# Two mixed recurrence and attention layers with dense and mixture-of-experts feed-forward

A Trainium2 kernel in Tile, and a series of changes to it. Each change is traced through the code, then its result is given.

The expert stage walks eight experts in the order of `KIND`, where a large expert holds 128 tokens and a small one packs the high and low parts of 64 tokens into 128 columns. For each of seven hidden blocks, `gate_up` for the next block is traced before `down` for the current one, while `run_ahead` keeps a few split weight pieces ready. TensorE does the products into PSUM, ScalarE and VectorE make the high and low parts, and the sync queue brings most of the weights. Side generators (`dispatch`, `combine`, the routing hook) are stepped between products, and `tick` fires deferred callbacks after each piece. Tile derives the semaphores and slots, while `in_order(mark)` keeps PE, Activation and DVE instructions in traced order.

## The inputs

The reference program's inputs, by name, type and shape:

~~~text
x: float32 [1, 256, 1024]
norm_mix_0: float32 [1024]
w_in_0: float32 [1024, 2208]
shift_mu_0: float32 [1792]
rw_w0_0: float32 [512]
rw_w2_0: float32 [64, 512]
rw_a0_0: float32 [512]
rw_a2_0: float32 [64, 512]
rw_g2_0: float32 [128, 512]
rw_kk_0: float32 [512]
rw_ka_0: float32 [512]
rw_rk_0: float32 [8, 64]
rw_lnx_g_0: float32 [512]
rw_lnx_b_0: float32 [512]
mla_qnorm_0: float32 [256]
mla_wuq_0: float32 [256, 768]
mla_kvnorm_0: float32 [128]
mla_wukv_0: float32 [128, 1024]
w_out_0: float32 [1024, 1024]
norm_ffn_0: float32 [1024]
ffn_wg_0: float32 [1024, 2816]
ffn_wu_0: float32 [1024, 2816]
ffn_wd_0: float32 [2816, 1024]
norm_mix_1: float32 [1024]
w_in_1: float32 [1024, 3080]
fox_bf_1: float32 [8]
w_out_1: float32 [1024, 1024]
norm_ffn_1: float32 [1024]
router_1: float32 [1024, 8]
moe_wg_1: float32 [8, 1024, 3584]
moe_wu_1: float32 [8, 1024, 3584]
moe_wd_1: float32 [8, 3584, 1024]
final_norm: float32 [1024]
~~~

## The kernel

This version passes the check below. Parts that the changes do not touch are left out, as marked.

~~~python
import math
from contextlib import ExitStack, contextmanager
import numpy as np
import concourse.bass as bass
import concourse.tile as tile
from concourse import mybir
from concourse.bass import ds
F32 = mybir.dt.float32
F32R = mybir.dt.float32r
BF = mybir.dt.bfloat16
I32 = mybir.dt.int32
I16 = mybir.dt.int16
U8 = mybir.dt.uint8
AF = mybir.ActivationFunctionType
OP = mybir.AluOpType
AX = mybir.AxisListType
PSUM = bass.MemoryType.PSUM
S = 256
D = 1024
NH = 8
DFF = 2816
NFB = DFF // 128
NE = 8
DE = 3584
NFC = DE // 512
CDEC = -math.exp(-0.5)
NEG = -1.0e30
NWRAW = 6
NRAW2 = 7
NRAW3 = 1
NRAW0 = 4
AHEAD = 2
PRE = 2
PLACE = (0, 4, 1, 5, 2, 6, 3, 7)
KIND = "LSLSLSLS"
NLARGE = 4
def _consts():
    p = np.arange(128)
# ... lines 39 to 48 left out
    def rope(dim):
        inv = (f(10000.0) ** (-np.arange(0, dim, 2, dtype=f) / f(dim))).astype(f)
        ang = np.arange(S, dtype=f)[:, None] * inv[None, :]
        co, si = np.cos(ang), np.sin(ang)
        r = np.concatenate([co, co, -si, si], 1).reshape(2, 128, 2 * dim)
        return np.ascontiguousarray(r.transpose(1, 0, 2).reshape(128, 4 * dim)).astype(f)
# ... lines 55 to 63 left out
    d["iota"] = np.broadcast_to(np.arange(128, dtype=f) - 1024.0, (128, 128)).astype(f)
    k = {"fold": np.concatenate([np.eye(64), np.eye(64)]).astype(f),
         "place": np.broadcast_to(np.array(PLACE, f), (128, 8)).copy(),
         "number": np.broadcast_to(e.astype(f), (128, 8)).copy()}
    return c, d, k, np.concatenate(msk, 1)
_CST, _CSL, _CSK, _MSK = _consts()
def _offsets(c):
    r, o = {}, 0
    for k, v in c.items():
        r[k] = (o, v.shape[1])
        o += v.shape[1]
    return r, o
_COFF, NCST = _offsets(_CST)
_LOFF, NCSL = _offsets(_CSL)
_KOFF, NCSK = _offsets(_CSK)
_VOFF = {}
# ... lines 80 to 83 left out
NVEC = _o
def build(tc, I, out, dbg=None, upto=99):
    with ExitStack() as es:
        _build(tc, tc.nc, es, I, out, dbg or {}, upto)
def _build(tc, nc, es, I, out, dbg, upto):
    const = es.enter_context(tc.tile_pool(name="const", bufs=1))
    wraw = es.enter_context(tc.tile_pool(name="wraw", bufs=NWRAW))
    whl = es.enter_context(tc.tile_pool(name="whl", bufs=3))
    small = es.enter_context(tc.tile_pool(name="small", bufs=2))
    def left(stack, name, bufs):
        return stack.enter_context(tc.tile_pool(name=name, bufs=bufs, reuse_waits="tile"))
    def right(stack, name, bufs):
        return stack.enter_context(tc.tile_pool(name=name, bufs=bufs, side="right", reuse_waits="tile"))
    big = {}
    def set_big(stack, bufs):
        big[0] = left(stack, "big", bufs)
    def b4(shape, name, dt=F32):
        return big[0].tile(shape, dt, name=name, tag="b4")
    banks = {}
    def set_banks(stack, **counts):
        banks.clear()
        for t, n in counts.items():
            banks[t] = stack.enter_context(tc.tile_pool(name="ps_" + t, bufs=n, space=PSUM, reuse_waits="tile"))
    def ps(shape, name, tag="ps"):
        return banks[tag].tile(shape, F32, name=name, tag=tag)
    @contextmanager
    def in_order(start=None):
        traced = nc.cur_bb.bb.instructions
        start = len(traced) if start is None else start
        yield
        prev = {}
        for i in traced[start:]:
            if i.engine in (mybir.EngineType.PE, mybir.EngineType.Activation, mybir.EngineType.DVE):
                if i.engine in prev:
                    tc.add_manual_dep(i, prev[i.engine], mybir.DependencyInfo(
                        mybir.DependencyClass.NoSync, mybir.DependencyReason.DATA), reason="in order")
                prev[i.engine] = i.name
    def dump(name, ap):
        if name in dbg:
            nc.sync.dma_start(dbg[name], ap)
    def load_pieces(src, n, piece, mid=None):
        raws = []
        for j in range(0, n, piece):
            raw = wraw.tile([128, 1024], F32, name="raw", tag="raw")
            w = min(piece, n - j)
            nc.sync.dma_start(raw[:, :w], src[:, j:j + w])
            raws.append(raw[:, :w])
            if len(raws) == 2 and mid is not None:
                mid()
        return raws
    def stream(src, n, piece=1024):
        raws = load_pieces(src, n, piece)
        def split(i):
            return split_raw(raws[i])
        return split
    def split_raw(raw):
        w = raw.shape[-1]
        hi = whl.tile([128, 1024], F32R, name="whi", tag="whi")
        lo = whl.tile([128, 1024], F32R, name="wlo", tag="wlo")
        split_to(hi[:, :w], lo[:, :w], raw)
        return hi[:, :w], lo[:, :w]
    def split_to(hi, lo, src):
        nc.scalar.copy(out=hi, in_=src)
        nc.vector.tensor_tensor(out=lo, in0=src, in1=hi.bitcast(F32), op=OP.subtract)
    def mm3(o, a, b, start, stop):
        nc.tensor.matmul(o, lhsT=a[0], rhs=b[0], start=start, stop=False)
        nc.tensor.matmul(o, lhsT=a[1], rhs=b[0], start=False, stop=False)
        nc.tensor.matmul(o, lhsT=a[0], rhs=b[1], start=False, stop=stop)
    h = const.tile([128, 2, D], F32, name="h")
    xv = I["x"].rearrange("(t p) d -> p t d", p=128)
    nc.sync.dma_start(h[:, 0], xv[:, 0])
    ident = const.tile([128, 128], F32, name="ident")
    csk = const.tile([128, NCSK], F32, name="csk")
    before = ExitStack()
    es.enter_context(before)
    bconst = before.enter_context(tc.tile_pool(name="bconst", bufs=1))
    vec = bconst.tile([128, NVEC], F32, name="vec")
    csl = bconst.tile([128, NCSL], F32, name="csl")
    def gain(k, n=D, t=None, o=0, eng=None):
        g = t if t is not None else b4([128, D], "gain")
        src = I[k]
        (eng or nc.gpsimd).dma_start(g[:, o:o + n],
                                     bass.AP(tensor=src.tensor, offset=src.offset, ap=[[0, 128], [1, n]]))
        return g
    def C(k):
        for offs, t in ((_COFF, cst), (_LOFF, csl), (_KOFF, csk)):
            if k in offs:
                o, n = offs[k]
                return t[:, o:o + n]
    def V(k, j):
        o, n = _VOFF[k]
        return vec[:, o + j:o + j + 1]
    pair_ = const.tile([128, 2], F32, name="eps")
    eps, dummy = pair_[:, 0:1], pair_[:, 1:2]
    nc.vector.memset(eps, 1e-6)
    def preload(func, after=None):
        after = eps if after is None else after.bitcast(F32)
        nc.scalar.activation(dummy, after, func, bias=eps, scale=0.0)
    preload(AF.Sqrt)
    rw = const.tile([128, 8, NE], F32, name="router")
    nc.gpsimd.dma_start(rw, I["router"].rearrange("(k p) e -> p k e", p=128))
    trib, onesb = (const.tile([128, 128], BF, name=n) for n in ("trib", "onesb"))
    iota = const.tile([128, 128], I16, name="iota")
    identb, causb = (bconst.tile([128, 128], BF, name=n) for n in ("identb", "causb"))
    def late_consts(pool):
        nc.sync.dma_start(csl, I["csl"])
        nc.sync.dma_start(csk, I["csk"])
        t = pool.tile([128, 6, 64], F32, name="T")
# ... lines 192 to 198 left out
    class Blocks:
        def __init__(self, n, name, alloc):
            self.t = [(alloc([128, 4, S], name + "h", F32R), alloc([128, 4, S], name + "l", F32R))
                      for _ in range(-(-n // 4))]
        def __call__(self, k, s=slice(None)):
            hi, lo = self.t[k // 4]
            return hi[:, k % 4, s], lo[:, k % 4, s]
        def four(self, q, s=slice(None)):
            hi, lo = self.t[q]
            return hi[:, :, s], lo[:, :, s]
    def tok(tb):
        return slice(tb * 128, (tb + 1) * 128)
# ... lines 211 to 218 left out
    def rstd(tb, junk, mid=None):
        ss = small.tile([128, 2], F32, name="ss", bufs=4)
        for q in range(2):
            o = junk[:, half[q % (junk.shape[-1] // 512)]]
            nc.scalar.activation(o, h[:, tb, half[q]], AF.Square, accum_out=ss[:, q:q + 1])
        if mid is not None:
            mid()
        nc.vector.tensor_scalar(ss[:, 0:1], ss[:, 0:1], 1.0 / D, 1e-6, op0=OP.mult, op1=OP.add)
        rs = small.tile([128, 1], F32, name="rs", bufs=4)
        nc.scalar.activation(rs, ss[:, 1:2], AF.Sqrt, bias=ss[:, 0:1], scale=1.0 / D)
        if mid is None:
            nc.vector.reciprocal(rs, rs)
        return rs
    class Norm:
        def __init__(self, g, t, alloc=None):
            self.g, self.t = g, t
            self.u = alloc and Blocks(8, "u", alloc)
        def rstd(self, tb):
            self.rs = rstd(tb, self.t[tb])
        def scale(self, tb, q):
            c = half[q]
            nc.vector.scalar_tensor_tensor(self.t[tb][:, c], h[:, tb, c], self.rs, self.g[:, c],
                                           op0=OP.mult, op1=OP.mult)
        def transpose(self, tb, q, tag="ps"):
            pt = ps([128, 4, 128], "pt", tag)
            for k in range(4):
                kb = 4 * q + k
                nc.tensor.transpose(pt[:, k, :], self.t[tb][:, kb * 128:(kb + 1) * 128], ident)
            return pt
        def block(self, tb, q, tag="ps"):
            hi, lo = self.u.four(q, tok(tb))
            split_to(hi, lo, self.transpose(tb, q, tag))
    class First:
        def __init__(self, src, n, help_, mid=None):
            self.n, self.w, self.help = n, {}, help_
            self.raws = load_pieces(src, 8 * n, 2 * n, mid)
        def split(self, i):
            raw, n = self.raws[i], self.n
            hi = whl.tile([128, 1024], F32R, name="whi", tag="whi")[:, :2 * n]
            lo = whl.tile([128, 1024], F32R, name="wlo", tag="wlo")[:, :2 * n]
            nc.scalar.copy(out=hi, in_=raw)
            for eng, c in ((nc.vector, slice(0, n)), (self.help, slice(n, 2 * n))):
                eng.tensor_tensor(out=lo[:, c], in0=raw[:, c], in1=hi[:, c].bitcast(F32), op=OP.subtract)
            self.w[i] = hi, lo
        def run(self, N, sink, tag="ps", at=2):
            acc = [ps([128, self.n], "tp", tag) for _ in range(2)]
            for j, (i, tb) in enumerate(((0, 0), (1, 0), (2, 0), (0, 1), (1, 1), (2, 1), (3, 0), (3, 1))):
                if j == at:
                    for q in range(2):
                        N.block(1, q)
                if i not in self.w:
                    self.split(i)
                tok_step(acc, N.u, self.w[i], self.n, i, tb)
                if i == 3:
                    sink(tb, acc[tb])
    def ring_gain(k):
        return gain(k, t=wraw.tile([128, D], F32, name="raw", tag="raw"))
    def norm_tiles(stack, t=None):
        up = right(stack, "u", 4)
        if t is None:
            tp = right(stack, "un", 2)
            t = [tp.tile([128, D], F32, name="un") for _ in range(2)]
        return t, lambda s, n, d: up.tile(s, d, name="u", tag="u")
# ... lines 282 to 317 left out
    def attention(att, qT, kT, vtok, scale, res, tags):
        tS, tP, tO = tags
        sums = att.tile([128, 2, NH], F32, name="sums")
        ri = att.tile([128, 2, NH], F32, name="ri")
        y = [b4([128, NH, 64], "yt") for _ in range(2)]
        for hh in range(NH):
            j = hh % 4
            if j == 0:
                O = ps([128, 2, 4, 64], "O", tO)
# ... lines 327 to 333 left out
            mx = att.tile([128, 2], F32, name="mx")
            nc.vector.tensor_reduce(mx[:, 0:1], sc[:, 0:128], axis=AX.X, op=OP.max)
            nc.vector.tensor_reduce(mx[:, 1:2], sc[:, 128:384], axis=AX.X, op=OP.max)
            nm = att.tile([128, 2], F32, name="nm")
            nc.vector.tensor_scalar(nm, mx, -scale, None, op0=OP.mult)
            P = att.tile([128, 384], F32, name="P")
# ... lines 340 to 347 left out
            PT = att.tile([128, 384], F32, name="PTs")
# ... lines 349 to 400 left out
    def tok_step(acc, u, w, n, i, tb):
        for k in range(2):
            kb = 2 * i + k
            c = slice(k * n, (k + 1) * n)
            mm3(acc[tb], u(kb, tok(tb)), (w[0][:, c], w[1][:, c]), kb == 0, kb == 7)
# ... lines 406 to 420 left out
    def col_proj(src, nb, m, u, sink):
        sp = stream(src, nb * 8 * m, piece=8 * m)
        for j in range(nb):
# ... lines 424 to 429 left out
            yield
    def run(*gens):
        gens = list(gens)
        while gens:
            for g in list(gens):
                if next(g, "end") == "end":
                    gens.remove(g)
    def first_steps(gen, n):
        for _ in range(n):
            next(gen)
            yield
    def spread(gen, every, fill):
        for n, _ in enumerate(gen):
            if n % every == every - 1:
                next(fill, None)
        run(fill)
    def chain(*gens):
        for g in gens:
            yield from g
# ... lines 449 to 458 left out
    with ExitStack() as l0:
        set_banks(l0, ps=4, pp0=2, pp1=2)
        lc = left(l0, "l0const", 1)
        cst = lc.tile([128, NCST], F32, name="cst")
        cmask = lc.tile([128, 6, 64], U8, name="cmask")
# ... lines 464 to 470 left out
        def b1(name, w=S):
            return ch.tile([128, w], F32, name=name, tag="b1")
# ... lines 473 to 477 left out
        N = Norm(g0, [b4([128, D], "un") for _ in range(2)], b4)
# ... lines 479 to 489 left out
        omu = rp.tile([128, 14], F32, name="omu")
        mo = _VOFF["mu"][0]
        nc.vector.tensor_scalar(omu, vec[:, mo:mo + 14], -1.0, 1.0, op0=OP.mult, op1=OP.add)
        oka = rp.tile([128, 4], F32, name="oka")
        ko = _VOFF["ka"][0]
        nc.vector.tensor_scalar(oka, vec[:, ko:ko + 4], -1.0, 1.0, op0=OP.mult, op1=OP.add)
        rmask = rp.tile([128, S], F32, name="rmask")
        nc.gpsimd.memset(rmask, 1.0)
        nc.gpsimd.memset(rmask.rearrange("p (c t) -> p c t", t=64)[:, :, 0:1], 0.0)
        def c4(ap):
            return ap.rearrange("p (c t) -> p c t", t=64)
        def shift(b, acc, dst):
            t = b1("sh")
            nc.gpsimd.memset(t[:, 0:1], 0.0)
            nc.scalar.activation(t[:, 1:S], acc[:, 0:S - 1], AF.Copy, scale=V("mu", b))
            nc.vector.scalar_tensor_tensor(dst, acc, omu[:, b:b + 1], t, op0=OP.mult, op1=OP.add)
# ... lines 506 to 510 left out
        def lora(w, x):
            a = ps([128, S], "lo")
            nc.tensor.matmul(a, lhsT=w, rhs=x, start=True, stop=True)
            return a
# ... lines 515 to 531 left out
        def out_gates():
            for b in range(4):
                gg[b] = b1("gg")
                nc.vector.tensor_copy(gg[b], lora(wg2[:, b * 128:(b + 1) * 128], z["g", 0]))
        def decay(b):
            L = b1("L")
            nc.vector.tensor_tensor_scan(L, rmask, sg[b], 0.0, op0=OP.mult, op1=OP.add)
            Pt[b] = rp.tile([128, 260], F32, name=f"Pt{b}")
# ... lines 540 to 544 left out
        def keys(bs):
# ... lines 546 to 550 left out
            n2 = rt.tile([128, 3, 2, 2, 2], F32, name="rn")
# ... lines 552 to 574 left out
        def blockdiag(name, n=1, bufs=2):
            t = rt.tile([128, n, 4, 128], F32, name=name, bufs=bufs)
            nc.gpsimd.memset(t[0:64, :, :, 64:128], 0.0)
            nc.gpsimd.memset(t[64:128, :, :, 0:64], 0.0)
            return t
        halves = (slice(0, 64), slice(64, 128))
        def pair(p):
# ... lines 582 to 584 left out
            KR = rt.tile([128, 4, 2, 64], F32, name="KR")
# ... lines 586 to 598 left out
            G = [rt.tile([128, 2, 4, 128], F32, name=f"G{w}") for w in range(2)]
# ... lines 600 to 610 left out
            U = rt.tile([128, 4, 128], F32, name="U")
            nc.gpsimd.tensor_copy(U, ident[:, None, :].to_broadcast([128, 4, 128]))
            def part(x, lv, w):
                return x.rearrange("p c (b h m) -> p c b h m", h=2, m=1 << lv)[:, :, :, w, :]
            def packed(x, lv):
                return x.rearrange("p c (b m) -> p c b m", m=1 << lv)
            def take(lv, src):
                mk = cmask[:, lv, :].rearrange("p (b m) -> p b m", m=1 << lv)[:, None]
                nc.vector.copy_predicated(part(U, lv, 1), mk.to_broadcast([128, 4, 64 >> lv, 1 << lv]), src)
            take(0, part(An, 0, 1))
            X = rt.tile([128, 4, 128], F32, name="X")
            nc.gpsimd.memset(X, 0.0)
            T = rt.tile([128, 4, 128], F32, name="T")
            nc.gpsimd.memset(T, 0.0)
            tk = [rt.tile([128, 4, 128], F32, name=f"tok{w}") for w in range(2)]
# ... lines 626 to 659 left out
            mv[p] = rt.tile([128, 4, 2], F32, name="mv")
            Sp = None
            for c in range(4):
# ... lines 663 to 666 left out
                W = rt.tile([128, 64], F32, name="W")
# ... lines 668 to 671 left out
                SA = rt.tile([128, 64], F32, name="SA")
                nc.scalar.activation(SA, a_, AF.Copy, scale=-1.0)
                yield
                if c < 3:
# ... lines 676 to 678 left out
                    Sn = rt.tile([128, 64], F32, name="S")
                    dec = Pv[:, c, 64:65]
                    if c:
                        SD = rt.tile([128, 64], F32, name="SD")
# ... lines 683 to 692 left out
                bn = rt.tile([128, 6], F32, name="bn")
# ... lines 694 to 699 left out
        def finish(p, table=False):
# ... lines 701 to 703 left out
            st = rt.tile([128, 3, 4], F32, name="st")
# ... lines 705 to 730 left out
        kr = rp.tile([128, 2, 32], F32, name="kr")
        lat = [rp.tile([128, 384], F32, name=f"lat{tb}") for tb in range(2)]
        yb = []
        def lat_sink(tb, acc):
            ss = small.tile([128, 3, 2], F32, name="mss")
# ... lines 736 to 752 left out
            def lt(k, tb):
                return lat_[0][:, k, tok(tb)], lat_[1][:, k, tok(tb)]
# ... lines 755 to 841 left out
        def sqrt_table():
            preload(AF.Sqrt, yb[0](3)[0][:, 0:1])
            yield
        def y_ba(k, *a):
            return ya[0](k - 4, *a) if k > 3 else yb[0](k, *a)
# ... lines 847 to 865 left out
        N = Norm(ring_gain("norm_ffn_0"), *norm_tiles(u0))
# ... lines 867 to 870 left out
    with ExitStack() as l0:
# ... lines 872 to 875 left out
        hid = Blocks(NFB, "hid", lambda s, n, d: hp_.tile(s, d, name=n, tag="hid"))
        held = {}
        def gu_tok_sink(i):
            def sink(tb, acc):
                if i == 0:
                    sgt = held[tb] = hw.tile([128, 512], F32, name="sgt")
                    nc.scalar.activation(sgt, acc, AF.Silu)
                    return
                hm = hw.tile([128, 512], F32, name="hm")
# ... lines 885 to 891 left out
        def gu_sink(j, acc):
# ... lines 893 to 895 left out
            sgt = hw.tile([128, S], F32, name="sgt")
            nc.scalar.activation(sgt, held[0], AF.Silu)
            hm = hw.tile([128, S], F32, name="hm")
# ... lines 899 to 909 left out
        def a8(shape, name, dt=F32):
            return a8p.tile(shape, dt, name=name, tag="a8")
        l1 = ExitStack()
        es.enter_context(l1)
        t = unp.tile([128, 2, D], F32, name="un")
        N = Norm(ring_gain("norm_mix_1"), *norm_tiles(l1, [t[:, tb] for tb in range(2)]))
# ... lines 916 to 928 left out
    with l1:
# ... lines 930 to 934 left out
        qz = [mp.tile([128, NH, S], F32, name="qz0"), a8([128, NH, S], "qz1")]
        kz = mp.tile([128, NH, S], F32, name="kz")
        kT = kv1[:, 0]
        vts = [mp.tile([128, 2, NH, 64], F32, name="v0"), kv1[:, 1].rearrange("p a b -> p (a b)").rearrange(
# ... lines 939 to 968 left out
        def q_sink(j, acc):
            nc.scalar.copy(out=qz[0][0:64, 2 * j, :], in_=acc[0:64])
            nc.scalar.copy(out=qz[0][64:128, 2 * j + 1, :], in_=acc[64:128])
        def k_sink(j, acc):
            nc.vector.tensor_copy(kz[0:64, 2 * j, :], acc[0:64])
            nc.vector.tensor_copy(kz[64:128, 2 * j + 1, :], acc[64:128])
        def v_sink(i):
            def sink(tb, acc):
                nc.scalar.copy(out=vts[i][:, tb].rearrange("p h v -> p (h v)"), in_=acc)
            return sink
        def attend(i, res):
            return attention(att, lambda hh, tb: qz[i][:, hh, tok(tb)],
                             lambda hh, n: kT[:, hh // 2, 0:n] if i else kz[:, hh, 0:n],
                             lambda sb, hh: vts[i][:, sb, hh, :], 0.125, res, ("S", "P", "O"))
        tab = C("rope64").rearrange("p (t d) -> p t d", t=2)
        def qk_sink(w):
            def sink(tb, acc):
                rr = rr_.tile([128, NH, 64], F32, name="rr")
                rope(lambda n, w: rr_.tile([128, w], F32, name=n, bufs=3), rr,
                     acc.rearrange("p (h d) -> p h d", d=64), tab, 64, tb, NH)
                rf = rr.rearrange("p h d -> p (h d)")
                def turned():
                    pt = ps([128, 4, 128], "pt")
                    for k in range(4):
                        nc.tensor.transpose(pt[:, k, :], rf[:, k * 128:(k + 1) * 128], ident)
                    t = tok(tb)
                    if w:
                        nc.scalar.copy(out=kT[:, :, t], in_=pt)
                    else:
                        zz = qz[1].rearrange("p (j i) s -> p j i s", i=2)
                        nc.scalar.copy(out=zz[0:64, :, 0, t], in_=pt[0:64])
                        nc.scalar.copy(out=zz[64:128, :, 1, t], in_=pt[64:128])
# ... lines 1001 to 1003 left out
        def load(src, eng=None):
# ... lines 1005 to 1008 left out
            raw = a8([128, 2048], "mraw") if p is a8p else p.tile([128, 2048], F32, name="mraw", tag="mraw")
# ... lines 1010 to 1012 left out
        def load_early():
            early.append(load(I["moe"][0, 0, len(early)]))
# ... lines 1015 to 1035 left out
    t = unp.tile([128, 2, D], F32, name="un")
    N = Norm(ring_gain("norm_ffn_1"), [t[:, tb] for tb in range(2)])
# ... lines 1038 to 1042 left out
    rt = rtp.tile([128, 2, 5, NE], F32, name="route")
    L, m, rank, comb, gm = (rt[:, :, i] for i in range(5))
    mb = rtp.tile([128, 2, NE], BF, name="mb")
    overi = rtp.tile([128, 1], I32, name="overi")
    byt = rtp.tile([128, 3, NE], F32, name="byt")
    cnt, place, room = (byt[:, i] for i in range(3))
    rank_t, comb_t, first_, which = L, m, gm[:, 0], gm[:, 1]
    idx = rtp.tile([128, NE], I32, name="idx")
    junk = ps([128, 512], "junk", "P")
    scales = {}
    cmp3 = whl.tile([128, 1024], F32R, name="whi", tag="whi").bitcast(F32)[:, 0:3 * NE * NE].rearrange(
        "p (w i j) -> p w i j", w=3, i=NE)
    cmp_ = cmp3[:, 0:2]
    def lower(t):
        nj, ni = (C("number")[:, None, :], C("number")[:, :, None])
        nc.vector.tensor_tensor(out=t, in0=nj.to_broadcast([128, NE, NE]), in1=ni.to_broadcast([128, NE, NE]), op=OP.is_lt)
    def turn(tb, q, copy):
        pt = ps([128, 4, 128], "pt", "S")
        for k in range(4):
            nc.tensor.transpose(pt[:, k, :], h[:, tb, (4 * q + k) * 128:(4 * q + k + 1) * 128], ident)
        copy(out=tT[:, tb, 4 * q:4 * q + 4], in_=pt)
    def logits(tb, ks):
        for kb in ks:
            nc.tensor.matmul(lg[tb][:, 0, :], lhsT=tT[:, tb, kb, :], rhs=rw[:, kb, :], start=kb == 0, stop=kb == 7)
    def gained(tb):
        for c in half:
            nc.gpsimd.tensor_tensor(out=N.t[tb][:, c], in0=h[:, tb, c], in1=N.g[:, c], op=OP.mult)
    def scaled(tb):
        for c in half:
            nc.scalar.activation(N.t[tb][:, c], N.t[tb][:, c], AF.Copy, scale=scales[tb])
        if tb:
            preload(AF.Silu, scales[tb])
# ... lines 1075 to 1087 left out
    def slots(tb, r):
        nc.vector.scalar_tensor_tensor(rank[:, tb], mb[:, tb], -1024.0, r, op0=OP.mult, op1=OP.add)
    def slots1():
        scales[1] = rstd(1, junk, lambda: scaled(0))
        def between():
            nc.vector.reciprocal(scales[1], scales[1])
            scaled(1)
        top2(1, between)
        psl1.close()
        set_banks(es, ps=3, gu=2, hT=1, Y=2)
        yield
        rkp = ps([128, 2, NE], "rank")
        nc.tensor.matmul(rkp[:, 0, :], lhsT=onesb, rhs=mb[:, 0], start=True, stop=False)
        nc.tensor.matmul(rkp[:, 0, :], lhsT=trib, rhs=mb[:, 1], start=False, stop=True)
        nc.tensor.matmul(rkp[:, 1, :], lhsT=onesb, rhs=mb[:, 0], start=True, stop=False)
        nc.tensor.matmul(rkp[:, 1, :], lhsT=onesb, rhs=mb[:, 1], start=False, stop=True)
        slots(1, rkp[:, 0])
        yield
        nc.vector.tensor_copy(cnt, rkp[:, 1, :])
    def gates():
# ... lines 1108 to 1111 left out
        yield
        preload(AF.Silu, comb[:, 0, 0:1])
        nc.vector.tensor_tensor(out=comb, in0=comb, in1=mb, op=OP.mult)
        nc.vector.tensor_reduce(gm[:, :, 1], comb, axis=AX.X, op=OP.add)
        nc.vector.reciprocal(gm[:, :, 1], gm[:, :, 1])
        nc.vector.tensor_tensor(out=comb, in0=comb, in1=gm[:, :, 1:2].to_broadcast([128, 2, NE]), op=OP.mult)
        yield
        yield from turns()
    def sq8(ap):
        return ap.rearrange("p (i j) -> p i j", i=NE)
    def turns():
        nc.vector.tensor_copy(first_, cnt)
        nc.vector.tensor_scalar(first_[:, 0:1], cnt[:, 0:1], 1024.0, None, op0=OP.add)
        t = mt.tile([128, 256], F32, name="sel", bufs=1)
# ... lines 1126 to 1156 left out
    def experts(kinds, late=None, hook=None):
        X, SEL = {}, {}
        side = [iter(())]
        last = len(kinds) - 1
        deferred = []
        def after(n, f):
            deferred.append([n, f])
        def tick():
            for d in list(deferred):
                d[0] -= 1
                if d[0] == 0:
                    deferred.remove(d)
                    d[1]()
        def weights(e, fc, j):
            if late is None or e == 0:
                return I["moe"][e, fc, j]
            return I["moe"][ds(turn_reg[e], 1), fc, j].rearrange("o p n -> (o p) n")
        def col(e, w):
            t = (rank, comb) if late is None or e == 0 else (rank_t, comb_t)
            return lambda tb: t[w][:, tb, e:e + 1]
        def dispatch(e, late=None):
            large = kinds[e] == "L"
            sel = mt.tile([128, 2, 128], F32, name="sel", bufs=1)
            rk = col(e, 0)
            def pick(tb):
                if large:
                    nc.vector.tensor_scalar(sel[:, tb, :], iota, rk(tb), None, op0=OP.is_equal)
                else:
                    nc.vector.tensor_scalar(sel[:, tb, :].rearrange("p (a b) -> p a b", a=2),
                                            iota[:, None, 0:64].to_broadcast([128, 2, 64]), rk(tb), None,
                                            op0=OP.is_equal)
            def gather(q, k, tb):
                c = slice((4 * q + k) * 128, (4 * q + k + 1) * 128)
                nc.tensor.matmul(pts[q][:, k, :], lhsT=N.t[tb][:, c], rhs=sel[:, tb, :],
                                 start=tb == 0 and (k == 0 or late is None), stop=tb == 1 and (k == 3 or late is None))
            pts = {}
            def parts(q):
                if q == 0:
                    X[e] = mo.tile([128, 2, 8, 128], F32R, name="x")
                split_to(X[e][:, 0, 4 * q:4 * q + 4], X[e][:, 1, 4 * q:4 * q + 4], pts[q])
            def turned():
                pt = ps([128, 2, 128], "selT")
                for tb in range(2):
                    nc.tensor.transpose(pt[:, tb, :], sel[:, tb, :], ident)
                yield
                sT = SEL[e] = mt.tile([128, 2, 128], F32R, name="sT")
                nc.scalar.copy(out=sT, in_=pt)
                yield
            pick(0)
            if late is None:
                pick(1)
            yield
            if not large:
                pt = ps([128, 8, 64], "xT")
                for kb in range(8):
                    for tb in range(2):
                        nc.tensor.matmul(pt[:, kb, :], lhsT=N.t[tb][:, kb * 128:(kb + 1) * 128], rhs=sel[:, tb, 0:64],
                                         start=tb == 0, stop=tb == 1)
                    if kb % 2:
                        yield
                yield from turned()
                yield "parts"
                for _ in range(2):
                    yield
                X[e] = mo.tile([128, 2, 8, 128], F32R, name="x")[:, 0]
                split_to(X[e][:, :, 0:64], X[e][:, :, 64:128], pt)
            else:
                if late is not None:
                    next(late)
                    for q in range(2):
                        pts[q] = ps([128, 4, 128], "xT")
                        for k in range(4):
                            gather(q, k, 0)
                            if (q, k) == (1, 1):
                                next(late)
                    pick(1)
                    next(late, None)
                for q in range(2):
                    if late is None:
                        pts[q] = ps([128, 4, 128], "xT")
                    for k in range(4):
                        if late is None:
                            gather(q, k, 0)
                        gather(q, k, 1)
                        if k % 2:
                            yield
                    if late is not None:
                        parts(q)
                yield from turned()
                if late is None:
                    yield "parts"
                    for q in range(2):
                        yield
                        parts(q)
        units = [(0, 0, j) for j in range(4)]
        for e in range(len(kinds)):
            for fc in range(NFC):
                if fc + 1 < NFC:
                    units += [(e, fc + 1, j) for j in range(4)]
                elif e < last:
                    units += [(e + 1, 0, j) for j in range(4)]
                units += [(e, fc, j) for j in (4, 5)]
        raws, ready = [(sp, i) for sp in early for i in range(2)], []
        del units[:len(early)], early[:]
        def load_unit(eng=None):
            sp = load(weights(*units.pop(0)), eng)
            raws.extend((sp, i) for i in range(2))
        def run_ahead(n=1 + AHEAD):
            while len(ready) < n and (raws or units):
                if not raws:
                    load_unit()
                    if not units:
                        gf[0] = gain("final_norm", t=wraw.tile([128, D], F32, name="raw", tag="raw"), eng=nc.sync)
                sp, i = raws.pop(0)
                ready.append(sp(i))
        def piece():
            run_ahead()
            return ready.pop(0)
        def products(large, terms):
            for o, a, b, start, stop in terms:
                for i, x in enumerate(a if large else (a,)):
                    nc.tensor.matmul(o, lhsT=x, rhs=b[0], start=start and i == 0, stop=False)
            for o, a, b, start, stop in terms:
                nc.tensor.matmul(o, lhsT=a[0] if large else a, rhs=b[1], start=False, stop=stop)
        def gate_up(e, fc):
            large = kinds[e] == "L"
            acc = []
            sums = {}
            for w in range(2):
                a = ps([128, 512], "gu", "gu")
                for i in range(4):
                    wh, wl = piece()
                    terms = []
                    for k in range(2):
                        kb = 2 * i + k
                        c = slice(k * 512, (k + 1) * 512)
                        x = (X[e][:, 0, kb, :], X[e][:, 1, kb, :]) if large else X[e][:, kb, :]
                        terms.append((a, x, (wh[:, c], wl[:, c]), kb == 0, kb == 7))
                    products(large, terms)
                    tick()
                    next(side[0], None)
                acc.append(a)
                if not large:
                    t = sums[w] = mt.tile([128, 512], F32, name=("msg", "mhl")[w], **({} if w else {"bufs": 1}))
                    after(1 if (e, fc) == (last, NFC - 1) else 3, lambda t=t, a=a: nc.scalar.copy(out=t, in_=a))
            end = (e, fc) == (last, NFC - 1)
            if not large:
                return fold(sums, end)
            sgt = mt.tile([128, 512], F32, name="msg", bufs=1)
            nc.scalar.activation(sgt, acc[0], AF.Silu)
            if end:
                preload(AF.Sqrt)
            nc.vector.tensor_tensor(out=sgt, in0=sgt, in1=acc[1], op=OP.mult)
            return sgt
        def fold(sums, end):
            H = mt.tile([128, 4, 128], F32R, name="mhh")
            t = mt.tile([128, 512], F32, name="mhl").rearrange("p (w f t) -> p w f t", w=2, f=4)
            pt = []
            def turned():
                pt.append(ps([128, 2, 4, 64], "hT", "hT"))
                for w in range(2):
                    for f in range(4):
                        nc.tensor.matmul(pt[0][:, w, f, :], lhsT=sums[w][:, f * 128:(f + 1) * 128], rhs=C("fold"),
                                         start=True, stop=True)
            def silu():
                nc.scalar.activation(t[:, 0], pt[0][:, 0], AF.Silu)
                if end:
                    preload(AF.Sqrt)
            def times():
                nc.vector.tensor_tensor(out=t[:, 1], in0=t[:, 0], in1=pt[0][:, 1], op=OP.mult)
            def parts():
                split_to(H[:, :, 0:64], H[:, :, 64:128], t[:, 1])
            for n, f in zip((2, 3, 3, 4) if end else (4, 8, 8, 11), (turned, silu, times, parts)):
                after(n, f)
            return H
        def hidden_T(sgt):
            pt = ps([128, 4, 128], "hT", "hT")
            for f in range(4):
                nc.tensor.transpose(pt[:, f, :], sgt[:, f * 128:(f + 1) * 128], ident)
            hi = mt.tile([128, 4, 128], F32R, name="mhh")
            lo = mt.tile([128, 4, 128], F32R, name="mhl")
            split_to(hi, lo, pt)
            return hi, lo
        def down(e, fc, hd, Y, nx, every=0):
            large = kinds[e] == "L"
            turn = nx is not None and kinds[e if fc + 1 < NFC else e + 1] == "L"
            for f in range(4):
                wh, wl = piece()
                if turn and f == (3 if (e, fc) != (last, NFC - 2) else 2):
                    nx = hidden_T(nx)
                x = (hd[0][:, f, :], hd[1][:, f, :]) if large else hd[:, f, :]
                products(large, [(Y[q], x, (wh[:, half[q]], wl[:, half[q]]), fc == 0 and f == 0, fc == NFC - 1 and f == 3)
                                 for q in range(2)])
                for _ in range(every):
                    next(side[0], None)
                tick()
            return nx
        def combine(e, Y, wait):
            yh, yl = mo.tile([128, D], F32R, name="yh"), mo.tile([128, D], F32R, name="yl")
            for q in range(2):
                for _ in range(wait if q == 0 else 2):
                    yield
                c = half[q]
                split_to(yh[:, c], yl[:, c], Y[q])
            yield
            sT = SEL[e]
            cb = col(e, 1)
            for tb in range(2):
                for q in range(2):
                    c = half[q]
                    a = ps([128, 512], "cmb")
                    nc.tensor.matmul(a, lhsT=sT[:, tb, :], rhs=yh[:, c], start=True, stop=False)
                    nc.tensor.matmul(a, lhsT=sT[:, tb, :], rhs=yl[:, c], start=False, stop=True)
                    nc.vector.scalar_tensor_tensor(h[:, tb, c], a, cb(tb), h[:, tb, c], op0=OP.mult, op1=OP.add)
                    for _ in range(3):
                        yield
        if late is not None:
            for _ in range(NRAW2):
                load_unit()
            load_unit(nc.gpsimd)
            for n in range(PRE):
                run_ahead(n + 1)
                yield
        run(dispatch(0, late))
        run_ahead()
        hd = gate_up(0, 0)
        def until_parts(steps):
            for step in steps:
                if step == "parts":
                    return
                yield
        def turned():
            nonlocal hd
            yield
            hd = hidden_T(hd)
        side[0] = turned()
        for e in range(len(kinds)):
            Y = [ps([128, 512], "Y", "Y") for _ in range(2)]
            for fc in range(NFC):
                if fc + 1 < NFC:
                    nx = gate_up(e, fc + 1)
                elif e < last:
                    nx = gate_up(e + 1, 0)
                else:
                    nx = None
                if fc == NFC - 3 and e < last:
                    nxt = dispatch(e + 1)
                    side[0] = until_parts(nxt)
                    hd = down(e, fc, hd, Y, nx, 2)
                    run(side[0])
                elif fc == NFC - 2 and e < last:
                    side[0] = nxt
                    hd = down(e, fc, hd, Y, nx, 1)
                    run(nxt)
                else:
                    hd = down(e, fc, hd, Y, nx)
                if (e, fc) == (0, 1) and hook is not None:
                    side[0] = hook()
            side[0] = combine(e, Y, 3 if e < last else 0)
        run(side[0])
    ring[:0] = [wraw2] * NRAW2 + [a8p]
    moe = experts(KIND, slots1(), gates)
    last = 99
    for n, step in enumerate(out_):
        if step == "tail":
            mark = len(nc.cur_bb.bb.instructions)
        if step == "first":
            gained(0)
            scales[0] = rstd(0, junk)
            last = n
        if n == last + 1 and PRE:
            next(moe)
        if step is None and n == last + 2:
            for q in range(2):
                turn(0, q, nc.scalar.copy)
    gained(1)
    if PRE > 1:
        next(moe)
    def keep_warm(n):
        t = ps([128, 512], "warm", "ps")
        for _ in range(n):
            nc.tensor.matmul(t, lhsT=onesb, rhs=onesb[:, None, :].to_broadcast([128, 4, 128]), start=True, stop=True)
    logits(0, range(4))
    keep_warm(1)
    turn(1, 0, nc.scalar.copy)
    turn(1, 1, nc.vector.tensor_copy)
    keep_warm(1)
# ... lines 1444 to 1446 left out
    logits(1, range(6))
    nc.tensor.matmul(lg[0][:, 1, :], lhsT=trib, rhs=mb[:, 0], start=True, stop=True)
    logits(1, range(6, 8))
    slots(0, lg[0][:, 1])
    l1l.close()
    before.close()
    mt = left(es, "moet", 2)
    mo = left(es, "moe", 1)
    wraw3 = left(es, "wraw3", NRAW3)
    ring[:0] = [wraw] * (NWRAW // 2) + [a8p] + [wraw3] * NRAW3
    dump("h3", h)
    if upto <= 3:
        return
    if upto <= 4:
        return
    ov = out.rearrange("(t p) d -> p t d", p=128)
    def final():
        ot = [wraw.tile([128, D], F32, name="raw", tag="raw") for _ in range(2)]
        for tb in range(2):
            r = small.tile([128, 1], F32, name="rf", bufs=4)
            nc.scalar.activation(ot[tb], h[:, tb], AF.Square, accum_out=r)
            nc.scalar.activation(r, r, AF.Sqrt, bias=eps, scale=1.0 / D)
            nc.vector.reciprocal(r, r)
            for q in range(2):
# ... lines 1471 to 1473 left out
    with in_order(mark):
        run(moe)
        final()
    rv = nc.values_load(overi[0:1, 0:1])
    with tc.If(rv > 0):
        for tb in range(2):
            nc.vector.tensor_tensor(out=rank[:, tb], in0=rank[:, tb], in1=room, op=OP.subtract)
        run(experts("L" * NE))
        final()
    with tc.If(rv > 128):
        nc.vector.tensor_scalar(rank, rank, -128.0, None, op0=OP.add)
        run(experts("L" * NE))
        final()
def _cols(w, m=128):
    k, n = w.shape
    return w.reshape(k // 128, 128, n // m, m).transpose(1, 2, 0, 3).reshape(128, -1)
def _rows(w):
    k, n = w.shape
    return w.reshape(k // 128, 128, n).transpose(1, 0, 2).reshape(128, -1)
def layout(a):
# ... lines 1494 to 1498 left out
    for i, b in ((1, 0), (1, 1), (0, 0), (2, 0), (0, 1), (2, 1), (1, 2), (1, 3), (0, 2), (2, 2), (0, 3), (2, 3)):
        blk.append(rk[i][:, b * 128:(b + 1) * 128])
    w_in_0 = np.concatenate([_cols(np.concatenate(blk, 1)), _rows(w[:, 1792:2208])], 1)
    lora = np.zeros((128, 1536), f)
# ... lines 1503 to 1506 left out
    def put(k, v, n):
        o = _VOFF[k][0]
        vec[:, o:o + n] = v.reshape(n, 128).T
# ... lines 1510 to 1519 left out
    w_in_1 = np.concatenate([_cols(w[:, 1536:1544], 8), _cols(w[:, 0:512]), _cols(w[:, 512:1024]), _rows(w[:, 1024:1536])]
                            + [_rows(w[:, 1544 + i * 512:1544 + (i + 1) * 512]) for i in range(3)], 1)
    moe = np.empty((NE, NFC, 6, 128, 2048), f)
    for i, n in enumerate(("moe_wg_1", "moe_wu_1")):
        v = a[n].reshape(NE, 2, 4, 128, NFC, 512).transpose(0, 4, 1, 3, 2, 5)
        moe[:, :, 2 * i:2 * i + 2] = v.reshape(NE, NFC, 2, 128, 2048)
    v = a["moe_wd_1"].reshape(NE, NFC, 2, 2, 128, D).transpose(0, 1, 2, 4, 3, 5)
    moe[:, :, 4:6] = v.reshape(NE, NFC, 2, 128, 2048)
    r = dict(x=a["x"].reshape(S, D), vec=vec, w_in_0=w_in_0, lora=lora,
             mla_w=np.concatenate([_rows(a["mla_wuq_0"]), a["mla_wukv_0"]], 1),
# ... lines 1530 to 1536 left out
def kernel(**inputs):
    import concourse.bacc as bacc
    from concourse.bass_utils import run_bass_kernel_spmd
    arrays = layout(inputs)
    nc = bacc.Bacc("TRN2", target_bir_lowering=False, num_devices=1)
    I = {k: nc.dram_tensor(f"in_{k}", v.shape, mybir.dt.from_np(v.dtype), kind="ExternalInput").ap()
         for k, v in arrays.items()}
    out = nc.dram_tensor("out", (S, D), F32, kind="ExternalOutput").ap()
# ... lines 1545 to 1549 left out
~~~

## The check

Each version is built for the chip and then run in the instruction-level simulator with its race detector on. The run must end, and the outputs must be finite and agree with the reference within bounds. A version can fail by a data race (a PSUM bank conflict among them), a semaphore race, a deadlock, NaN or inf, wrong values, a read of memory that it has not written, or a refusal by the build. The simulator fills memory that was never written with NaN and refuses most reads of bytes that still belong to an earlier tile. Tile gives a tile its slot at its first write; tiles of one tag take their slots in the order in which the code first writes them, while other ready work may be reordered; a deadlock over slots is found when the kernel is built.

## Change 1, to the kernel above

This one passes the check and is taken as given; a later change starts from it.

~~~diff
--- before.py
+++ after.py
@@ -1206,7 +1206,9 @@
             if late is None:
                 pick(1)
             yield
+            x = X[e] = mo.tile([128, 2, 8, 128], F32R, name="x")
             if not large:
+                X[e] = x[:, 0]
                 pt = ps([128, 8, 64], "xT")
                 for kb in range(8):
                     for tb in range(2):
~~~

## Change 2, on top of change 1

~~~diff
--- before.py
+++ after.py
@@ -1191,9 +1191,7 @@
                                  start=tb == 0 and (k == 0 or late is None), stop=tb == 1 and (k == 3 or late is None))
             pts = {}
             def parts(q):
-                if q == 0:
-                    X[e] = mo.tile([128, 2, 8, 128], F32R, name="x")
-                split_to(X[e][:, 0, 4 * q:4 * q + 4], X[e][:, 1, 4 * q:4 * q + 4], pts[q])
+                split_to(x[:, 0, 4 * q:4 * q + 4], x[:, 1, 4 * q:4 * q + 4], pts[q])
             def turned():
                 pt = ps([128, 2, 128], "selT")
                 for tb in range(2):
@@ -1220,8 +1218,7 @@
                 yield "parts"
                 for _ in range(2):
                     yield
-                X[e] = mo.tile([128, 2, 8, 128], F32R, name="x")[:, 0]
-                split_to(X[e][:, :, 0:64], X[e][:, :, 64:128], pt)
+                split_to(x[:, 0, :, 0:64], x[:, 0, :, 64:128], pt)
             else:
                 if late is not None:
                     next(late)
@@ -1382,11 +1379,6 @@
         run(dispatch(0, late))
         run_ahead()
         hd = gate_up(0, 0)
-        def until_parts(steps):
-            for step in steps:
-                if step == "parts":
-                    return
-                yield
         def turned():
             nonlocal hd
             yield
@@ -1402,10 +1394,12 @@
                 else:
                     nx = None
                 if fc == NFC - 3 and e < last:
-                    nxt = dispatch(e + 1)
-                    side[0] = until_parts(nxt)
+                    side[0] = nxt = dispatch(e + 1)
                     hd = down(e, fc, hd, Y, nx, 2)
-                    run(side[0])
+                    for step in nxt:
+                        if step == "parts":
+                            break
+                    side[0] = iter(())
                 elif fc == NFC - 2 and e < last:
                     side[0] = nxt
                     hd = down(e, fc, hd, Y, nx, 1)
~~~

The change fills the `x` tile allocated early in `dispatch`, and replaces `until_parts` with a loop that looks for "parts" after `down`. Two things are to be checked: whether `X[e]` and `x` name the same bytes for both kinds of expert, and whether no `split_to` into the next `x` precedes `gate_up(e, NFC - 1)` reading the current one.

For a large expert `X[e]` is `x` itself: `parts` fills `x[:, 0, ...]` and `x[:, 1, ...]`, and `gate_up` reads `X[e][:, 0, kb, :]` and `X[e][:, 1, kb, :]`. For a small one `X[e] = x[:, 0]`, the write goes to both halves of `x[:, 0]`, and the read is `X[e][:, kb, :]`. Both kinds name the same bytes.

`dispatch(1)` yields once after the picks, four times over `kb` and twice in `turned()`, so `"parts"` is its eighth step. `down(0, 4, hd, Y, nx, 2)` steps the bare generator 4 x 2 = 8 times and discards that value. The `for step in nxt` loop then runs to the end, past `split_to(x[:, 0, :, 0:64], x[:, 0, :, 64:128], pt)`. This first write of expert 1's tile needs the single `x` slot of `mo`, held by expert 0's tile until `gate_up(0, 6)`, traced one `fc` later, has read it. That call consumes eight weight pieces; two are ready, and six still need an Activation copy in their split. `in_order(mark)` orders those copies after the one waiting for the slot, so neither side can advance.

Verdict: it deadlocks.

Result: the version deadlocked.

~~~text
DeadlockException: Deadlock detected!
Tile x_6882 (needed by I-6946, InstTensorCopy from kernel.py::146) is waiting for a slot of tag 'x' (without tag= or offset=, a tile's tag is its name) of pool 'moe' (bufs=1); all of that tag's slots are held by x_5976.
Tile mraw_7346 (needed by I-7347, InstDMACopy from kernel.py::1010) is waiting for a slot of tag 'mraw' (without tag= or offset=, a tile's tag is its name) of pool 'wraw0' (bufs=4); all of that tag's slots are held by mraw_6949, mraw_6971, mraw_6994, mraw_7328.
If the tiles on a line above must be live at the same time, raise bufs= for their tag or give some of them another tag.
  line 1541, in kernel: with tile.TileContext(nc) as tc:
~~~

## Change 3, to the kernel above

~~~diff
--- before.py
+++ after.py
@@ -1298,7 +1298,7 @@
                 acc.append(a)
                 if not large:
                     t = sums[w] = mt.tile([128, 512], F32, name=("msg", "mhl")[w], **({} if w else {"bufs": 1}))
-                    after(1 if (e, fc) == (last, NFC - 1) else 3, lambda t=t, a=a: nc.scalar.copy(out=t, in_=a))
+                    after(1, lambda t=t, a=a: nc.scalar.copy(out=t, in_=a))
             end = (e, fc) == (last, NFC - 1)
             if not large:
                 return fold(sums, end)
@@ -1322,12 +1322,10 @@
                 nc.scalar.activation(t[:, 0], pt[0][:, 0], AF.Silu)
                 if end:
                     preload(AF.Sqrt)
-            def times():
                 nc.vector.tensor_tensor(out=t[:, 1], in0=t[:, 0], in1=pt[0][:, 1], op=OP.mult)
-            def parts():
-                split_to(H[:, :, 0:64], H[:, :, 64:128], t[:, 1])
-            for n, f in zip((2, 3, 3, 4) if end else (4, 8, 8, 11), (turned, silu, times, parts)):
-                after(n, f)
+            after(2, turned)
+            after(3, silu)
+            after(4, lambda: split_to(H[:, :, 0:64], H[:, :, 64:128], t[:, 1]))
             return H
         def hidden_T(sgt):
             pt = ps([128, 4, 128], "hT", "hT")
~~~

The change gives every small-expert fold the short tick delays of the last one and merges `times` into `silu`. Two things are to be checked: whether a slot of tag `mhl` is free when `silu` first writes `t` while a large expert's `lo` awaits its last read in `down`, and whether each `sums` copy precedes `turned`.

Tag `mhl` has the two slots of `mt = left(es, "moet", 2)`. When a large expert gives way to a small one, `down(e, NFC - 1, ...)` reads `lo` through `hd[1]` until its fourth piece, so `lo` keeps one slot throughout. The previous `lo` had its last read in the `down` before. `sums[1]` takes the second slot at the first tick, and `turned` reads it at the second. `silu` first writes `t` at the third tick, so `t` follows `sums[1]` into that slot, waiting only for matmuls traced before it. `H` is first written at the fourth tick, when the older of the two `mhh` tiles has long been read.

The copy of `sums[0]` is queued with count 1 after the four pieces of `w` 0, so it fires at the first tick of `w` 1. `sums[1]` is copied at the first tick of the following `down`, and `turned` comes at the second. `down` has four pieces and four ticks, so the split into `H` is traced before the next `gate_up`, and before the `down` that reads `H`.

Verdict: it passes the check.

Result: the version passed the check.

## Change 4, to the kernel above

~~~diff
--- before.py
+++ after.py
@@ -26,10 +26,9 @@
 CDEC = -math.exp(-0.5)
 NEG = -1.0e30
 NWRAW = 6
-NRAW2 = 7
-NRAW3 = 1
+NRAW2 = 4
 NRAW0 = 4
-AHEAD = 2
+AHEAD = 5
 PRE = 2
 PLACE = (0, 4, 1, 5, 2, 6, 3, 7)
 KIND = "LSLSLSLS"
@@ -136,10 +135,13 @@
         def split(i):
             return split_raw(raws[i])
         return split
+    parts_ = [whl] * 3
     def split_raw(raw):
         w = raw.shape[-1]
-        hi = whl.tile([128, 1024], F32R, name="whi", tag="whi")
-        lo = whl.tile([128, 1024], F32R, name="wlo", tag="wlo")
+        p = parts_.pop(0)
+        parts_.append(p)
+        hi = p.tile([128, 1024], F32R, name="whi", tag="whi")
+        lo = p.tile([128, 1024], F32R, name="wlo", tag="wlo")
         split_to(hi[:, :w], lo[:, :w], raw)
         return hi[:, :w], lo[:, :w]
     def split_to(hi, lo, src):
@@ -1218,7 +1220,7 @@
                 yield "parts"
                 for _ in range(2):
                     yield
-                X[e] = mo.tile([128, 2, 8, 128], F32R, name="x")[:, 0]
+                X[e] = mo.tile([128, 8, 128], F32R, name="xs")
                 split_to(X[e][:, :, 0:64], X[e][:, :, 64:128], pt)
             else:
                 if late is not None:
@@ -1298,7 +1300,7 @@
                 acc.append(a)
                 if not large:
                     t = sums[w] = mt.tile([128, 512], F32, name=("msg", "mhl")[w], **({} if w else {"bufs": 1}))
-                    after(1 if (e, fc) == (last, NFC - 1) else 3, lambda t=t, a=a: nc.scalar.copy(out=t, in_=a))
+                    after(1, lambda t=t, a=a: nc.scalar.copy(out=t, in_=a))
             end = (e, fc) == (last, NFC - 1)
             if not large:
                 return fold(sums, end)
@@ -1312,22 +1314,24 @@
             H = mt.tile([128, 4, 128], F32R, name="mhh")
             t = mt.tile([128, 512], F32, name="mhl").rearrange("p (w f t) -> p w f t", w=2, f=4)
             pt = []
-            def turned():
-                pt.append(ps([128, 2, 4, 64], "hT", "hT"))
-                for w in range(2):
-                    for f in range(4):
-                        nc.tensor.matmul(pt[0][:, w, f, :], lhsT=sums[w][:, f * 128:(f + 1) * 128], rhs=C("fold"),
-                                         start=True, stop=True)
+            def turned(w, fs):
+                if not pt:
+                    pt.append(ps([128, 2, 4, 64], "hT", "hT"))
+                for f in fs:
+                    nc.tensor.matmul(pt[0][:, w, f, :], lhsT=sums[w][:, f * 128:(f + 1) * 128], rhs=C("fold"),
+                                     start=True, stop=True)
             def silu():
                 nc.scalar.activation(t[:, 0], pt[0][:, 0], AF.Silu)
-                if end:
-                    preload(AF.Sqrt)
             def times():
                 nc.vector.tensor_tensor(out=t[:, 1], in0=t[:, 0], in1=pt[0][:, 1], op=OP.mult)
             def parts():
                 split_to(H[:, :, 0:64], H[:, :, 64:128], t[:, 1])
-            for n, f in zip((2, 3, 3, 4) if end else (4, 8, 8, 11), (turned, silu, times, parts)):
+            for i in range(4):
+                after(2 if end else 2 + i, lambda i=i: turned(i // 2, range(2 * (i % 2), 2 * (i % 2) + 2)))
+            for n, f in zip((2, 2, 2) if end else (5, 6, 8), (silu, times, parts)):
                 after(n, f)
+            if end:
+                after(5, lambda: preload(AF.Sqrt))
             return H
         def hidden_T(sgt):
             pt = ps([128, 4, 128], "hT", "hT")
@@ -1351,7 +1355,7 @@
                     next(side[0], None)
                 tick()
             return nx
-        def combine(e, Y, wait):
+        def combine(e, Y, wait, parts):
             yh, yl = mo.tile([128, D], F32R, name="yh"), mo.tile([128, D], F32R, name="yl")
             for q in range(2):
                 for _ in range(wait if q == 0 else 2):
@@ -1359,6 +1363,7 @@
                 c = half[q]
                 split_to(yh[:, c], yl[:, c], Y[q])
             yield
+            yield from parts
             sT = SEL[e]
             cb = col(e, 1)
             for tb in range(2):
@@ -1392,6 +1397,9 @@
         side[0] = turned()
         for e in range(len(kinds)):
             Y = [ps([128, 512], "Y", "Y") for _ in range(2)]
+            gathers = e < last and (late is None or e == 0 or kinds[e] == "S")
+            both = late is not None and e > 0 and gathers and e + 2 <= last
+            then = ()
             for fc in range(NFC):
                 if fc + 1 < NFC:
                     nx = gate_up(e, fc + 1)
@@ -1399,20 +1407,28 @@
                     nx = gate_up(e + 1, 0)
                 else:
                     nx = None
-                if fc == NFC - 3 and e < last:
-                    nxt = dispatch(e + 1)
+                if fc == NFC - 3 and gathers:
                     side[0] = until_parts(nxt)
                     hd = down(e, fc, hd, Y, nx, 2)
                     run(side[0])
-                elif fc == NFC - 2 and e < last:
-                    side[0] = nxt
-                    hd = down(e, fc, hd, Y, nx, 1)
-                    run(nxt)
+                    if late is not None:
+                        side[0] = nxt
+                    if both:
+                        then = dispatch(e + 2)
+                        next(then)
+                elif fc == NFC - 2 and gathers:
+                    run(side[0])
+                    side[0] = until_parts(then) if both else nxt
+                    hd = down(e, fc, hd, Y, nx, 2 if both else 1)
+                    run(side[0])
                 else:
                     hd = down(e, fc, hd, Y, nx)
+                    if fc == NFC - 4 and gathers:
+                        nxt = dispatch(e + 1)
+                        next(nxt)
                 if (e, fc) == (0, 1) and hook is not None:
                     side[0] = hook()
-            side[0] = combine(e, Y, 3 if e < last else 0)
+            side[0] = combine(e, Y, 3 if e < last else 0, then)
         run(side[0])
     ring[:0] = [wraw2] * NRAW2 + [a8p]
     moe = experts(KIND, slots1(), gates)
@@ -1452,8 +1468,8 @@
     before.close()
     mt = left(es, "moet", 2)
     mo = left(es, "moe", 1)
-    wraw3 = left(es, "wraw3", NRAW3)
-    ring[:0] = [wraw] * (NWRAW // 2) + [a8p] + [wraw3] * NRAW3
+    ring[:0] = [wraw] * (NWRAW // 2) + [a8p]
+    parts_.extend([left(es, "whl2", AHEAD - 2)] * (AHEAD - 2))
     dump("h3", h)
     if upto <= 3:
         return
~~~

The change deepens weight prefetch with a second split pool, gives small experts an `xs` tile, retimes `fold`, and dispatches two experts ahead. Two things are to be checked: whether the `whl` and `whl2` slots cover all pieces `run_ahead` keeps ready, and whether the two `sT` slots suffice for every `SEL` entry live until `combine(e)` reads `SEL[e]`.

`AHEAD = 5` lets `run_ahead` hold six pieces. After the `extend`, `parts_` rotates three entries of `whl` and three of `whl2`, each pool with three slots, so six draws of the rotation take three from each. Pieces drawn earlier all used `whl`; a further `whl` draw there waits for an earlier piece's matmuls, which need no later split. This place holds.

Tag `sT` has two slots in `mt`, and `SEL[e]` is held until `combine(e)` has read it. At `e` 1, `both` is true. `fc` 4 runs `dispatch(2)` up to `"parts"`, so `SEL[1]` and `SEL[2]` fill both slots. It also starts `then = dispatch(3)`. At `fc` 5, `until_parts(then)` reaches `nc.scalar.copy(out=sT, in_=pt)` for expert 3, a third tile.

`SEL[1]` is freed by the matmuls of `combine(1)`, made `side[0]` only after `down(1, 6)`. Their `rhs` is `yh`, written by the `nc.scalar.copy` in `split_to`, or `yl`, which is computed from `yh`. `in_order(mark)` places that copy behind the waiting `sT` copy on Activation. `SEL[2]` is freed later still, by `combine(2)`, so the wait never ends.

Verdict: it deadlocks.

Result: the version deadlocked.

~~~text
DeadlockException: Deadlock detected!
Tile sT_8103 (needed by I-8104, InstTensorCopy from kernel.py::1205) is waiting for a slot of tag 'sT' (without tag= or offset=, a tile's tag is its name) of pool 'moet' (bufs=2); all of that tag's slots are held by sT_6940, sT_7944.
Tile mraw_8441 (needed by I-8442, InstDMACopy from kernel.py::1012) is waiting for a slot of tag 'mraw' (without tag= or offset=, a tile's tag is its name) of pool 'wraw2' (bufs=4); all of that tag's slots are held by mraw_8107, mraw_8133, mraw_8380, mraw_8402.
If the tiles on a line above must be live at the same time, raise bufs= for their tag or give some of them another tag.
  line 1561, in kernel: with tile.TileContext(nc) as tc:
~~~
